# A change to a kernel

A Trainium2 kernel in raw Bass. Each change is traced through the code before it is run; then its result is given, and at the end why.

## The inputs

From the reference program:

~~~python
D_MODEL = 1024
BATCH = 1
SEQ = 256
DEPTH = 1
N_META = 16
CONV_DIM = 512
CONV_WIDTH = 31
N_HEADS = 8
QK_NOPE_DIM = 64
QK_ROPE_DIM = 32
QK_HEAD_DIM = QK_NOPE_DIM + QK_ROPE_DIM
V_HEAD_DIM = 64
Q_LORA_RANK = 256
KV_LORA_RANK = 128
ROPE_THETA = 10000.0
Q_BLOCK = 128
N_BRANCHES = 2
N_EXPERTS = 32
TOP_K = 4
D_FF = 1024
SWIGLU_LIMIT = 7.0
SWIGLU_ALPHA = 1.702
MOE_BLOCK = 256
NORM_EPS = 1e-6
NEG_INF = -1e30
COLS_CONV = 2 * CONV_DIM
COLS_Q = Q_LORA_RANK
COLS_KV = KV_LORA_RANK + QK_ROPE_DIM
COLS_GATE = N_BRANCHES * D_MODEL
IN_COLS = COLS_CONV + COLS_Q + COLS_KV + COLS_GATE
SPLITS = (COLS_CONV, COLS_CONV + COLS_Q, COLS_CONV + COLS_Q + COLS_KV)
kernel_name = 'hybrid_meta_conv_mla_moe_layer'
_drawn_inputs = setup_inputs
def setup_inputs(seed: int = 0) -> dict:
    key = jax.random.key(seed)
    ks = jax.random.split(key, 32)
    f32 = jnp.float32
    def w(k, shape, fan_in):
        return jax.random.normal(k, shape, f32) * (fan_in ** -0.5)
    def gain(k, shape):
        return 1.0 + 0.02 * jax.random.normal(k, shape, f32)
    def bias(k, shape, s=0.02):
        return s * jax.random.normal(k, shape, f32)
    Dp = DEPTH
    return {
        'x': jax.random.normal(ks[0], (BATCH, SEQ, D_MODEL), f32),
        'meta_tokens': jax.random.normal(ks[1], (N_META, D_MODEL), f32),
        'attn_norm_w': gain(ks[2], (Dp, D_MODEL)),
        'w_in': w(ks[3], (Dp, D_MODEL, IN_COLS), D_MODEL),
        'conv_dw_w': w(ks[4], (Dp, CONV_WIDTH, CONV_DIM), CONV_WIDTH),
        'conv_dw_b': bias(ks[5], (Dp, CONV_DIM)),
        'conv_ln_w': gain(ks[6], (Dp, CONV_DIM)),
        'conv_ln_b': bias(ks[7], (Dp, CONV_DIM)),
        'conv_pw2_w': w(ks[8], (Dp, CONV_DIM, D_MODEL), CONV_DIM),
        'q_a_norm_w': gain(ks[9], (Dp, Q_LORA_RANK)),
        'w_q_b': w(ks[10], (Dp, Q_LORA_RANK, N_HEADS * QK_HEAD_DIM), Q_LORA_RANK),
        'kv_a_norm_w': gain(ks[11], (Dp, KV_LORA_RANK)),
        'w_kv_b': w(ks[12], (Dp, KV_LORA_RANK, N_HEADS * (QK_NOPE_DIM + V_HEAD_DIM)), KV_LORA_RANK),
        'q_norm_w': gain(ks[13], (Dp, QK_HEAD_DIM)),
        'k_norm_w': gain(ks[14], (Dp, QK_HEAD_DIM)),
        'w_o_mla': w(ks[15], (Dp, N_HEADS * V_HEAD_DIM, D_MODEL), N_HEADS * V_HEAD_DIM),
        'gate_b': bias(ks[16], (Dp, COLS_GATE)),
        'w_out': w(ks[17], (Dp, D_MODEL, D_MODEL), D_MODEL),
        'ffn_norm_w': gain(ks[18], (Dp, D_MODEL)),
        'router_w': w(ks[19], (Dp, D_MODEL, N_EXPERTS), D_MODEL),
        'router_b': bias(ks[20], (Dp, N_EXPERTS), 0.01),
        'w_gate_up': w(ks[21], (Dp, N_EXPERTS, D_MODEL, 2 * D_FF), D_MODEL),
        'b_gate_up': bias(ks[22], (Dp, N_EXPERTS, 2 * D_FF)),
        'w_down': w(ks[23], (Dp, N_EXPERTS, D_FF, D_MODEL), D_FF),
        'b_down': bias(ks[24], (Dp, N_EXPERTS, D_MODEL)),
    }
def setup_inputs(seed=0):
    import zlib
    import numpy as np
    out = dict(_drawn_inputs(seed))
    spreads = {}
    factors = {'kv_a_norm_w': 3.008,
     'q_norm_w': 4.393,
     'k_norm_w': 3.296,
     'gate_b': 3.162,
     'b_gate_up': 5.309,
     'b_down': 6.093}
    for name, (base, spread) in spreads.items():
        noise = np.random.default_rng([zlib.crc32(name.encode()), seed]).standard_normal(out[name].shape)
        drawn = base * np.exp(spread * noise) if base else spread * noise
        out[name] = __import__('jax').numpy.asarray(drawn.astype(out[name].dtype))
    for name, factor in factors.items():
        out[name] = (out[name] * factor).astype(out[name].dtype)
    return out
~~~

## The kernel

This version passes the check below. Parts that the changes do not touch are left out, as marked.

~~~python
from contextlib import ExitStack
import numpy as np
import concourse.bass as bass
from concourse import mybir
F32 = mybir.dt.float32
BF16 = mybir.dt.bfloat16
I32 = mybir.dt.int32
U32 = mybir.dt.uint32
ALU = mybir.AluOpType
ACT = mybir.ActivationFunctionType
AX_X = mybir.AxisListType.X
P = 128
D = 1024
KD = D // P
# ... lines 15 to 21 left out
H = 8
NOPE, ROPE, VD = 64, 32, 64
# ... lines 24 to 29 left out
E = 32
BIAS_STEPS = 15
TOPK = 4
FF = 1024
SLOTS = 64
EXTRA = SEQ * TOPK // SLOTS
GC, GR = 4, 2
DC, DR = 2, 4
PER, RING10 = GC + DC, 10
ROUND = 5
SIDE = [0, 1, 0, 1, 2]
# ... lines 41 to 47 left out
def constants():
# ... lines 49 to 57 left out
    half = ROPE // 2
    inv = np.float32(10000.0) ** (-np.arange(half, dtype=np.float32) / np.float32(half))
    for col, first in [(C_RK, META), (C_RK + 32, META + 128), (C_RK + 64, 0), (C_RQ, META), (C_RQ + 32, META + 128)]:
# ... lines 61 to 68 left out
def bank_plan():
    plan, turns = {}, [[] for _ in range(8)]
    def add(job, bank, release, value):
        plan[job] = (bank, len(turns[bank]), (release, value))
        turns[bank].append(job)
# ... lines 74 to 89 left out
    for i, (job, release, value) in enumerate(order):
        add(job, i % 8, release, value)
# ... lines 92 to 105 left out
    for i, job in enumerate(OUT_PARTS):
        add(("ho",) + job, [0, 1, 2, 3, 4][i], "h1_ready", i + 1)
    for i, job in enumerate(OUT_PARTS):
        add(("ht",) + job, 7, "hT_ready" if i < 4 else "hT_last", i + 1 if i < 4 else 1)
    add(("lg", 0), 5, "logits_ready", 1)
# ... lines 111 to 117 stand in the diff
    if n == E - 1:
        return PER * n - 1 + c
    return PER * n - 2 + c if n else c
def down_piece(n, h):
    if n == E - 1:
        return PER * n + 4 + h
    if n == E - 2:
        return PER * n + 4 + 5 * h
    return PER * n + 8 + h
# ... lines 127 to 132 stand in the diff
    return ORDER[k]
def in_pairs(n, c):
    return n > 2 and (n > 3 or c >= GC) and n < (E - 2 if c < GC else E - 3)
def in_fours(k):
    n, c = ORDER[k]
    return 6 < n < E - 5 and c < GC and (k - c) % RING10 <= RING10 - GC
def loads_of():
    counts, table = [0] * RING10, {}
    for k in range(PER * E):
        slot, paired = k % RING10, in_pairs(*piece_number(k))
        if not (paired and slot % 2) and k not in ALONE:
            counts[slot] += 16
        table[k] = counts[slot]
        if paired and slot % 2:
            table[k - 1, "pair"] = counts[slot - 1]
    return table, counts
def piece_use(n, h):
    return down_piece(n, h) + 1
def layer(nc, a, out):
    plan, turns = bank_plan()
    ctx = ExitStack()
    with ctx:
        named = {}
        def sem(name):
            named[name] = ctx.enter_context(nc.semaphore(name))
            return named[name]
        GU, DN, W = 16384, 8192, 12248
        arena = ctx.enter_context(nc.sbuf_tensor("arena", [P, 2 * GU + DN + W], F32))
        psum = ctx.enter_context(nc.psum_tensor("psum", [P, 8, 512], F32))
        def words(at, n):
            return arena[:, at:at + n]
        def grid(at, x, y):
            return words(at, x * y).rearrange("p (x y) -> p x y", x=x)
        A0, D0, B0, W0 = 0, GU, GU + DN, 2 * GU + DN
        CHUNK = 4096
        slot_at = [CHUNK * s for s in range(RING10)]
        slot_gu = [grid(at, GR, 2 * FF) for at in slot_at]
# ... lines 170 to 173 left out
        RING = 6
# ... lines 175 to 210 left out
        WB = at
# ... lines 212 to 217 left out
        tmp = words(at, 2304)
        meta_sq = tmp[:, 0:D]
        prob = grid(at, 2, L); at += 2 * L
        sm = grid(at, 2, L); at += 2 * L
        probT = words(at, 4 * 3 * P).rearrange("p (b h k) -> p b h k", b=2, h=2); at += 4 * 3 * P
# ... lines 223 to 225 left out
        idle, ones_early, diag = words(WB, SEQ), words(WB + SEQ, P), grid(WB + SEQ + P, 3, P)
        hT = grid(WB, KD, P)
        mixT = grid(WB + 1024, KD, SEQ)
        h1 = grid(WB + 3072, 2, D)
        at = WB + 5248
        at += D
        bias_gu = words(at, FF).bitcast(BF16); at += FF
        ov_s = words(at, 320)
        rwt = grid(at, KD, E); at += KD * E
        ph_first = grid(at, 2, SLOTS); at += 2 * SLOTS
        tk = words(at, 512); at += 512
        wp = [grid(at, 2, P), grid(WB + 5248, 2, P), grid(at + 256, 2, P)]; at += 512
        ph = [grid(WB + 2048 + 2 * SLOTS * i, 2, SLOTS) for i in range(3)]
        pick = [words(at + 32 * i, 32).bitcast(BF16) for i in range(ROUND - 1)] + [words(WB + 5184, 32).bitcast(BF16)]; at += 128
        xe = [grid(at, KD, SLOTS), grid(WB + 5504, KD, SLOTS), grid(at + 512, KD, SLOTS)]; at += 1024
        sT = [grid(at, 2, P), grid(WB + 6016, 2, P), grid(at + 256, 2, P)]; at += 512
        fnw = words(at, KD); at += KD
        assert at <= W0 + W
        squares = xe[0].rearrange("p k s -> p (k s)")
        router_bias = tk[:, 384:384 + E]
        bias_dn = [words(W0 + C_MASK, 256).bitcast(BF16), tk[:, 128:384].bitcast(BF16)]
# ... lines 247 to 259 stand in the diff
        def cols(i, n):
            return small[:, i:i + n]
        ssx, rsx, knc, qnc, knr, qnr, hs = cols(0, 3), cols(3, 3), cols(6, 1), cols(7, 1), cols(8, 32), cols(40, 32), \
            cols(72, 24)
# ... lines 264 to 270 left out
        rankp, gate, maskt = (cols(i, 64).rearrange("p (t e) -> p t e", t=2) for i in (128, 192, 256))
        ovf = cols(320, 16)
        ove, ovb = cols(336, 16).bitcast(I32), cols(352, 16).bitcast(I32)
        bank_full = [sem(f"bank_full{b}") for b in range(8)]
        dve_step, act_step, pool_step = sem("dve_step"), sem("act_step"), sem("pool_step")
        in_ident, in_const, in_attn, in_rows, in_cols = (sem(n) for n in ("in_ident", "in_const", "in_attn", "in_rows", "in_cols"))
        in_x = [sem(f"in_x{t}") for t in range(3)]
        in_win = [sem(f"in_win{s}") for s in range(RING)]
        in_kv = sem("in_kv")
        in_wqb, in_wkvb, in_wo, in_pw2 = sem("in_wqb"), sem("in_wkvb"), sem("in_wo"), sem("in_pw2")
# ... lines 281 to 289 stand in the diff
                     "kraw_ready qraw_ready ksq_ready qsq_ready khvar_ready khroot_ready qhvar_ready qhroot_ready k_ready q_ready "
                     "kT_ready qT_ready max_ready exp_ready prob_ready probT_ready gT_ready gates_ready oT_ready conv_step "
# ... lines 292 to 298 stand in the diff
        S = type("Semaphores", (), named)
        block = ctx.enter_context(nc.Block())
        TR = [P, P, META]
        def places(t):
# ... lines 303 to 314 left out
        weights_gu, weights_dn = a["w_gate_up"][0], a["w_down"][0]
        def span(t):
            return META + P * (t + 1)
        def h1_row(t, k):
            return h1[:, t, :].rearrange("p (q j) -> p j q", j=KD)[:, k, :]
        @block.sync
        def _(sp):
            sp.dma_start(xpos[0:META, 2, :], a["meta_tokens"]).then_inc(in_x[2], 16)
            sp.dma_start(xpos[:, 0, :], x[0:P, :]).then_inc(in_x[0], 16)
            for half, landed in ((0, in_win[0]), (1, in_kv)):
                src = w_in.rearrange("(k p) c -> p k c", p=P)[:, 4 * half:4 * half + 4, COL_KV:COL_KV + KVL + ROPE]
                sp.dma_start(win[0][:, 4 * half:4 * half + 4, 0:KVL + ROPE], src).then_inc(landed, 16)
            sp.dma_start(xpos[:, 1, :], x[P:2 * P, :]).then_inc(in_x[1], 16)
            def load_win(i):
                slot, name = i % RING, pieces[i]
# ... lines 330 to 332 left out
                for to, frm, n in win_parts[name]:
                    sp.dma_start(win[slot][:, :, to:to + n], src[:, :, frm:frm + n]).then_inc(in_win[slot], 16)
            load_win(1)
            for src, row, n in [("conv_dw_b", R_DWB, 4), ("conv_ln_w", R_LNW, 4),
                                ("conv_ln_b", R_LNB, 4), ("q_a_norm_w", R_QA, 2), ("kv_a_norm_w", R_KVA, 1),
                                ("gate_b", R_GB, 16), ("ffn_norm_w", R_FFN, 8)]:
                sp.dma_start(rows[row:row + n, 0, :], a[src][0].rearrange("(r c) -> r c", c=P)
# ... lines 340 to 353 left out
            def load(e, piece, slot, words=None, landed=None):
                w = weights_gu if piece < GC else weights_dn
                src = w[e:e + 1] if isinstance(e, int) else w[bass.ds(e, 1)]
                if piece < GC:
                    if isinstance(e, int) and e == 0:
                        src = src[:, piece * GR * P:(piece + 1) * GR * P, :].rearrange("a (j p) f -> p (a j) f", j=GR)
                    else:
                        src = src.rearrange("a (p j) f -> p (a j) f", j=KD)[:, piece * GR:(piece + 1) * GR, :]
                else:
                    h = piece - GC
                    src = src.rearrange("a (p j) f -> p (a j) f", j=2 * DR)[:, h * DR:(h + 1) * DR, :]
                to = slot_gu[slot] if piece < GC else slot_dn[slot]
                if words:
                    width = 2 * FF if piece < GC else D
                    rows_in = slice(words[0] // width, -(-words[1] // width))
                    cols_in = slice(words[0] % width, (words[1] - 1) % width + 1)
                    to, src = to[:, rows_in, cols_in], src[:, rows_in, cols_in]
# ... lines 371 to 376 stand in the diff
                        sp.wait_ge(S.used, k - RING10 + 1)
                    load(*piece_number(k), k % RING10, EARLY_WORDS[k][i:i + 2], in_early[k] if value else None)
            def load_pair(e, piece, slot):
                w = weights_gu if piece < GC else weights_dn
                src = w[e:e + 1] if isinstance(e, int) else w[bass.ds(e, 1)]
                if piece < GC:
                    src = src.rearrange("a (p j) f -> p (a j) f", j=KD)[:, piece * GR:(piece + 2) * GR, :]
# ... lines 384 to 386 left out
                sp.dma_start(to[slot // 2], src).then_inc(in_slot[slot], 16)
            def load_four(e, slot):
                src = weights_gu[bass.ds(e, 1)] if not isinstance(e, int) else weights_gu[e:e + 1]
                sp.dma_start(quad_gu[slot], src.rearrange("a (p j) f -> p (a j) f", j=KD)).then_inc(in_slot[slot], 16)
            def load_last():
                src = weights_dn[E - 1].rearrange("(p j) f -> p j f", j=2 * DR)[:, DR:2 * DR, :]
                slot = (E * PER - 1) % RING10
                for j in range(DR):
                    sp.dma_start(slot_dn[slot][:, j, :], src[:, j, :]).then_inc(in_last[j], 16)
            def load_piece(k):
                load(*piece_number(k), k % RING10)
            sp.wait_ge(*piece_used["g", 3])
            load_piece(0)
            sp.wait_ge(*piece_used["g", 5])
            load_piece(1)
            sp.wait_ge(*piece_used["g", 7])
            for i in range(3):
                sp.dma_start(staged[E * i:E * (i + 1), 0:2 * FF], a["b_gate_up"][0]).then_inc(in_bias, 16)
                sp.dma_start(staged[E * i:E * (i + 1), 2 * FF:3 * FF], a["b_down"][0]).then_inc(in_bias, 16)
# ... lines 406 to 409 left out
            for t in range(2):
                sp.dma_start(h1[:, t, :], x[t * P:(t + 1) * P, :]).then_inc(in_res, 16)
            sp.dma_start(rwt, a["router_w"][0].rearrange("(k p) e -> p k e", p=P)).then_inc(in_router, 16)
            sp.dma_start(router_bias, a["router_b"][0].partition_broadcast(P)).then_inc(in_router, 16)
            load_piece(2)
            sp.wait_ge(S.ymix_ready, 4)
            load_piece(4)
            sp.wait_ge(S.mix_ready, 4)
# ... lines 418 to 427 stand in the diff
                    paired = in_pairs(e, piece)
                    if k in EARLY:
                        load_early(k)
                        continue
                    if in_fours(k):
                        if piece == 0:
                            sp.wait_ge(S.used, used + (k + GC - RING10))
                            load_four(expert + e, k % RING10)
                            sp.sem_inc(in_slot[k % RING10 + 2], 16)
                        continue
                    if paired and piece % 2:
                        continue
                    sp.wait_ge(S.used, used + (k + paired - RING10 + 1))
                    if k == down_piece(E - 2, 1):
                        load(e, piece, k % RING10, (0, 2 * D))
                        load(e, piece, k % RING10, (2 * D, 4 * D), in_late)
                    elif paired:
                        load_pair(expert + e, piece, k % RING10)
                    elif k < PER * E - 1:
                        load(expert + e, piece, k % RING10, landed=in_early[k] if k in ALONE else None)
                    else:
                        load_last()
            period, turns = ROUND * PER, (E - 2) // ROUND
            next_pieces(range(RING10, RING10 + period))
# ... lines 452 to 459 stand in the diff
                with sp.Fori(0, count) as j:
                    e = sp.value_load(ove[0:1, bass.ds(j, 1)], min_val=0, max_val=E - 1)
                    sp.wait_ge(S.used, PER * j + PER * E)
                    for piece in range(PER):
                        load(e, piece, GC + piece)
            for part in range(2):
                for t in range(2):
                    sp.wait_ge(S.fin_act if t else S.fin_dve, part + 1)
                    sp.dma_start(out[0, t * P:(t + 1) * P, part * 512:(part + 1) * 512], ysb[:, 2 * t + part, :]
# ... lines 469 to 471 left out
        def _(pool):
# ... lines 473 to 479 left out
            with nc.allow_non_contiguous_dma(reason="one value a partition"):
# ... lines 481 to 496 left out
            for level in range(3):
                rows_in = slice(0, E * (3 - level))
                for to, at, n in parts:
                    y = staged[rows_in, at:at + n]
                    if level:
                        nc.gpsimd.tensor_tensor(y, y, to[rows_in, :], ALU.subtract).then_inc(S.bias_step, 1)
                        done += 1
                if level:
                    pool.wait_ge(S.bias_step, done)
                for to, at, n in parts:
                    nc.gpsimd.tensor_copy(to[rows_in, :], staged[rows_in, at:at + n]).then_inc(S.bias_step, 1)
                    done += 1
                pool.wait_ge(S.bias_step, done)
            assert done == BIAS_STEPS
        @block.tensor
        def _(pe):
            mm = nc.tensor.matmul
            def fill(job):
                bank, turn, _ = plan[job]
                if turn:
                    release, value = plan[turns[bank][turn - 1]][2]
                    pe.wait_ge(named[release], value)
                return psum[:, bank, :]
            def filled(job, ins):
                ins.then_inc(bank_full[plan[job][0]], 1)
# ... lines 522 to 540 left out
            def project(b, piece, c0, m, n0, n):
                slot, value = piece_at[piece]
                pe.wait_ge(in_win[slot], value)
# ... lines 544 to 648 left out
            def gate_tile(s, first, last):
                b = fill(("gate", s)) if first == 0 else psum[:, plan["gate", s][0], :]
                slot, value = piece_at["g", s // 2]
                pe.wait_ge(in_win[slot], value)
# ... lines 653 to 661 left out
            def values(p):
# ... lines 663 to 669 left out
                for i in range(2):
                    mm(y[i][:, P:SEQ], v[:, 1, vh[i]], turned[i][:, 2 * P:3 * P], start=False, stop=False,
                       skip_group_check=True)
# ... lines 673 to 735 left out
            def router(t, first, last):
# ... lines 737 to 739 left out
                for k in range(first, last):
                    ins = mm(small_bank[:, LG[t]:LG[t] + E], hT[:, k, :], rwt[:, k, :], start=(t == 0 and k == 0),
                             stop=(k == KD - 1), skip_group_check=True)
                if last == KD:
                    filled(("lg", t), ins)
            def residual(t, c, first, last):
                mm(total(t, c)[:, first:last], ident, h1[:, t, c * 512 + first:c * 512 + last], start=(first == 0), stop=False,
                   skip_group_check=True)
# ... lines 748 to 760 left out
            fill(("rank", 0))
            mm(small_bank[:, RANK:RANK + E], tri, maskt[:, 0, :], start=False, stop=True, skip_group_check=True)
            filled(("rank", 0), mm(small_bank[:, RANK + E:RANK + 2 * E], ones, maskt[:, 0, :], start=False, stop=False,
                                   skip_group_check=True))
# ... lines 765 to 769 left out
            turn_state(OUT_PARTS[4])
            pe.wait_ge(S.hT_ready, 4)
            router(1, 4, 7)
            def gather_first(t, first, last):
# ... lines 774 to 782 stand in the diff
            gather_first(0, 0, KD)
            pe.wait_ge(S.mask_ready, 2)
# ... lines 785 to 793 stand in the diff
            G, U, X, Y = (psum[:, bank, :] for bank in range(4, 8))
            def gather(n, i):
                pe.wait_ge(S.built, n + 1)
                pe.wait_ge(S.sT_ready, n)
# ... lines 798 to 801 left out
                last.then_inc(S.gathered, 1)
# ... lines 803 to 806 left out
            def channels(y, half):
                return y.rearrange("p (q h r) -> p h q r", h=DC, r=DR)[:, half]
            def biases(n, p, first):
# ... lines 810 to 812 left out
                for half in range(2):
                    for o, b in ((0, G), (1, U)):
                        last = mm(b[64 * half:64 * half + 64, :], pick[p][0:PARTS, :],
                                  channels(bias_gu[0:PARTS, o * FF:(o + 1) * FF], half), start=first, stop=not first)
                return last
            def gate_up_part(i, c, piece, first=False, last_stops=True, parts=()):
                slot, loads, early = piece
                pe.wait_ge(in_slot[slot], loads)
                if early:
# ... lines 822 to 831 stand in the diff
                return last
            def gate_up(n, i, pieces, parts=()):
                pe.wait_ge(S.xe_ready, n + 1)
                for c in range(GC):
                    gate_up_part(i, c, pieces[c], parts=parts).then_inc(S.used, 1)
            def turn_act(n, b=Y):
# ... lines 838 to 842 left out
            def down_bias(p, b=Y):
                for c in range(2):
                    mm(b[64 * c:64 * c + 64, :], pick[p][0:PARTS, :], bias_dn[c][0:PARTS, :], start=True, stop=False)
            def down(n, p, pieces, halves=range(DC), b=Y, late=False):
# ... lines 847 to 849 left out
                for h in halves:
                    slot, loads, early = pieces[h]
                    pe.wait_ge(in_slot[slot], loads)
                    if early:
                        pe.wait_ge(*early)
                    for j in range(DR):
                        if late and j == DR // 2:
                            pe.wait_ge(in_late, 16)
                        for c in range(2):
                            last = mm(b[64 * c:64 * c + 64, :], aT[:, j, 64 * h:64 * h + 64],
                                      slot_dn[slot][:, j, c * 512:(c + 1) * 512], start=False,
                                      stop=(h == DC - 1 and j == DR - 1))
                    last.then_inc(S.used, 1)
# ... lines 863 to 884 left out
            def last_scatter(part, crossed):
                if crossed:
                    pe.wait_ge(S.pair_done, 2 * part + 2)
                for t in range(2):
                    c = 1 - t if crossed else t
                    last = mm(total(t, part)[:, 256 * c:256 * c + 256], sT[SIDE[0]][64 * c:64 * c + 64, t, :],
                              y_s[64 * c:64 * c + 64, 256 * part:256 * part + 256], start=False, stop=False,
                              skip_group_check=True)
# ... lines 893 to 895 left out
            def last_down(pieces):
# ... lines 897 to 904 left out
                last.then_inc(S.used, 1)
                for part in range(2):
# ... lines 907 to 916 left out
                    last.then_inc(S.used if part else S.down_half, 1)
# ... lines 918 to 922 left out
            per_turn = [48, 0] * (RING10 // 2)
            def landed(k, turn=0):
                early = (in_early[k], 16 * len(EARLY.get(k, [0, 0])) - 16) if k in in_early else None
                return k % RING10, loaded[k] + per_turn[k % RING10] * turn, early
            def gu_of(n, turn=0):
                return [landed(gate_up_piece(n, c), turn) for c in range(GC)]
            def dn_of(n, turn=0):
                return [landed(down_piece(n, h), turn) for h in range(DC)]
            free(4)
# ... lines 932 to 943 stand in the diff
                last = gate_up_part(first, c, gu_of(0)[c], first=True, last_stops=False,
                                    parts=[(0, 0), (0, FF)] if c == 0 else [(0, FF)])
                if c == GC - 1:
                    pe.wait_ge(S.bias_step, BIAS_STEPS)
                    last = biases(0, ROUND - 1, False)
# ... lines 949 to 954 stand in the diff
                turn(n, SIDE[u])
                turn_act(n - 1)
                gather(n + 1, after)
                down(n - 1, (u - 1) % ROUND, dn)
                biases(n + 1, (u + 1) % ROUND, True)
                scatter(n - 1, SIDE[u - 1])
            rounds = (E - 2) // ROUND
            with pe.Fori(0, rounds - 1) as it:
                for u in range(ROUND):
                    expert(ROUND * it + (1 + u), u, gu_of(1 + u, it), dn_of(u, it))
# ... lines 965 to 970 stand in the diff
            for c in range(GC):
                gate_up_part(SIDE[0], c, gu_of(E - 1)[c]).then_inc(S.used, 1)
                if c == 1:
                    turn(E - 1, SIDE[0])
            down(E - 2, ROUND - 1, dn_of(E - 2), halves=[1], late=True)
# ... lines 976 to 978 left out
            scatter(E - 2, SIDE[-1])
            last_down(dn_of(E - 1))
            pe.wait_ge(S.overflow_ready, 1)
            count = pe.value_load(ovni[0:1, :], min_val=0, max_val=EXTRA)
            with pe.If(count > 0):
                with pe.Fori(0, count) as j:
                    n = j + E
                    gather(n, 0)
                    pe.wait_ge(S.xe_ready, n + 1)
                    turn(n, 0)
                    pieces = [(GC + k, all_loads[GC + k] + 16 + 16 * j, None) for k in range(PER)]
# ... lines 990 to 992 left out
                    down(n, 0, pieces[GC:PER])
                    scatter_more(n, 0)
        @block.scalar
        def _(act):
            f = nc.scalar.activation
            def full(job):
                bank, turn, _ = plan[job]
                act.wait_ge(bank_full[bank], turn + 1)
                return psum[:, bank, :]
# ... lines 1002 to 1010 left out
            for i, t in enumerate((2, 0, 1)):
# ... lines 1012 to 1018 left out
                f(rsx[:, t:t + 1], ssx[:, t:t + 1], ACT.Sqrt, scale=1.0 / D, bias=eps).then_inc(S.xroot_ready, 1)
            def scales_out(i):
                at = slice(META + P, L) if i else slice(0, META + P)
                nc.scalar.copy(rs_row[:, at], full(("rs", i))[:, 0:at.stop - at.start]).then_inc(S.rs_ready, 1)
# ... lines 1023 to 1037 left out
            nc.scalar.copy(dw, b[:, 128:128 + TAPS * CT]).then_inc(S.par_ready, 1)
# ... lines 1039 to 1041 left out
            def conv_gate(j):
                if j >= 2:
                    act.wait_ge(S.convin_ready, j - 1)
                f(sig[:, j % 2, :], full(("cg", j))[:, 0:L], ACT.Sigmoid).then_inc(S.csig_ready, 1)
# ... lines 1046 to 1052 left out
            for t in range(3):
                for c in range(2):
# ... lines 1055 to 1058 left out
                    if t == 2:
                        nc.scalar.copy(v_heads[0:64, 0::2, :], b[0:64, 0::2, NOPE:NOPE + VD])
                        nc.scalar.copy(v_heads[64:P, 1::2, :], b[64:P, 1::2, NOPE:NOPE + VD]).then_inc(S.v_ready, 1)
                    else:
                        nc.scalar.copy(v_heads, b[:, :, NOPE:NOPE + VD]).then_inc(S.v_ready, 1)
# ... lines 1064 to 1091 left out
            def heads_out(j):
                nc.scalar.copy(oT[:, j, :], full(("ot", j))[:, 0:SEQ]).then_inc(S.oT_ready, 1)
# ... lines 1094 to 1096 left out
            for s in range(2 * H):
# ... lines 1098 to 1106 left out
                if t == 0:
                    nc.scalar.copy(turned[:, 0:P], b[:, 0:P]).then_inc(S.probT_ready, 1)
# ... lines 1109 to 1128 left out
            def square_sum(part):
                t, c, n = OUT_PARTS[part]
                act.wait_ge(S.h1_ready, part + 1)
                f(squares[:, 0:n], h1[:, t, c:c + n], ACT.Square, accum_out=ssq[:, part:part + 1]).then_inc(S.ssq_ready, 1)
            def turned_in(part):
                t, c, n = OUT_PARTS[part]
                b = full(("ht",) + OUT_PARTS[part])[:, 0:n]
                nc.scalar.copy(hT[:, c // P:(c + n) // P, :], b.rearrange("p (k n) -> p k n", n=P)).then_inc(S.hT_ready, 1)
            def root(t, part):
                act.wait_ge(S.ssq_ready, part + 1)
                act.wait_ge(S.rest_ready, 2 * t + 1)
                f(rsh[:, t:t + 1], ssq[:, part:part + 1], ACT.Sqrt, scale=1.0 / D, bias=rest[:, 2 * t:2 * t + 1]
# ... lines 1141 to 1148 left out
            full(("lg", 0))
            turned_in(2)
            square_sum(3)
            turned_in(3)
            square_sum(4)
            root(1, 4)
            load_table(ACT.Exp)
            for t in range(2):
# ... lines 1157 to 1162 stand in the diff
                nc.scalar.copy(sT[i], X[:, 0:2 * P].rearrange("p (t s) -> p t s", t=2)).then_inc(S.sT_ready, 1)
            def sigmoid(n):
                act.wait_ge(S.g_ready, n + 1)
                f(sg, g_s, ACT.Sigmoid, scale=ALPHA).then_inc(S.sg_ready, 1)
            def act_out(n, b=Y):
                act.wait_ge(S.aT_done, n + 1)
                nc.scalar.copy(aT, b.rearrange("p (c s) -> p c s", c=4)).then_inc(S.aT_ready, 1)
            def result_out(n, last_act=None, b=Y):
                if last_act is not None:
                    act.wait_ge(S.act_ready, last_act + 1)
                nc.scalar.copy(y_s, b).then_inc(S.y_ready, 1)
            turned_out(0, SIDE[-1])
            sigmoid(0)
            with act.Fori(0, (E - 2) // ROUND) as it:
                for u in range(ROUND):
                    n = ROUND * it + (1 + u)
                    turned_out(n, SIDE[u])
                    sigmoid(n)
                    act_out(n - 1)
                    act.wait_ge(S.used, PER * n + 4)
                    result_out(n - 1, n)
            act_out(E - 2)
            turned_out(E - 1, SIDE[0])
            sigmoid(E - 1)
            act.wait_ge(S.used, PER * E - 2)
            result_out(E - 2, E - 1)
            act_out(E - 1, X)
            for part in range(2):
                act.wait_ge(*((S.used, PER * E) if part else (S.down_half, 1)))
                at = slice(256 * part, 256 * part + 256)
                nc.scalar.copy(y_s[:, at], psum[:, 4 + part, 0:256]).then_inc(S.y_ready, 1)
            act.wait_ge(S.overflow_ready, 1)
            count = act.value_load(ovni[0:1, :], min_val=0, max_val=EXTRA)
            with act.If(count > 0):
                with act.Fori(0, count) as j:
# ... lines 1198 to 1201 left out
                    act.wait_ge(S.used, PER * n + PER)
                    result_out(n)
            for part in range(2):
                act.wait_ge(S.scattered if part else S.scattered0, count + E)
                nc.scalar.copy(ysb[:, 2 + part, :], psum[:, 2 + part, :]).then_inc(S.fin_act, 1)
        @block.vector
        def _(dve):
            chain = [0]
            tt, ts, stt = nc.vector.tensor_tensor, nc.vector.tensor_scalar, nc.vector.scalar_tensor_tensor
# ... lines 1211 to 1214 left out
            def full(job):
                bank, turn, _ = plan[job]
                dve.wait_ge(bank_full[bank], turn + 1)
                return psum[:, bank, :]
            def turned_in(job):
# ... lines 1220 to 1223 left out
                tt(rawT[:, 4 * c:4 * c + n, places(t)], b, w, ALU.mult).then_inc(S.raw_ready, 1)
# ... lines 1225 to 1244 left out
            nc.vector.tensor_copy(par[:, R_ATTN:R_ATTN + KD], full("pa")[:, 0:KD]).then_inc(S.pa_ready, 1)
# ... lines 1246 to 1256 left out
            tt(ckvn, full("ckv")[:, 0:L], rs_row, ALU.mult).then_inc(S.latent_ready, 1)
            tt(kpeT, full("kpe")[:, 0:L], rs_row, ALU.mult).then_inc(S.latent_ready, 1)
            dve.wait_ge(S.par_ready, 1)
            def conv_in(j):
                b = full(("ca", j))
                dve.wait_ge(S.csig_ready, j + 1)
                tt(hc[:, j, PAD:], b[:, 0:L], sig[:, j % 2, :], ALU.mult).then_inc(S.convin_ready, 1)
# ... lines 1264 to 1281 left out
            ts(rsb, full("ssk")[:, 0:L], 1.0 / KVL, EPS, ALU.mult, ALU.add).then_inc(S.lvar_ready, 1)
            ts(rsb2, full("ssq")[:, 0:SEQ], 1.0 / QL, EPS, ALU.mult, ALU.add).then_inc(S.lvar_ready, 1)
# ... lines 1284 to 1298 left out
            def rotary(y, tiles, nr, rope, sq_ready):
                n, half = tiles * H, ROPE // 2
# ... lines 1301 to 1328 left out
            tt(k_heads, k_heads, hs.unsqueeze(2).to_broadcast([P, 3 * H, HD]), ALU.mult).then_inc(S.k_ready, 1)
# ... lines 1330 to 1360 left out
            def channel_sum(y):
                link(tt(lnsum, y[:, 0:2, :], y[:, 2:4, :], ALU.add))
                tt(lnsum[:, 0, :], lnsum[:, 0, :], lnsum[:, 1, :], ALU.add).then_inc(S.lnsum_ready, 1)
# ... lines 1364 to 1376 left out
            ts(rsb2, full("lnvar")[:, 0:SEQ], 1.0 / CONV, EPS, ALU.mult, ALU.add).then_inc(S.lnvar_ready, 1)
            dve.wait_ge(S.lnroot_ready, 1)
            link(nc.vector.reciprocal(rsb2, rsb2))
            tt(acc, acc, rsb2.unsqueeze(1).to_broadcast([P, CT, SEQ]), ALU.mult).then_inc(S.lny_ready, 1)
# ... lines 1381 to 1399 left out
            def out_part(i):
                t, c, n = OUT_PARTS[i]
                y = h1[:, t, c:c + n]
                tt(y, full(("ho",) + OUT_PARTS[i])[:, 0:n], y, ALU.add).then_inc(S.h1_ready, 1)
# ... lines 1404 to 1406 left out
            def scores_of(t):
# ... lines 1408 to 1411 left out
                nc.vector.max(v8[:, t, :], logits[:, t, :]).then_inc(S.logits_ready, 1)
                dve.wait_ge(S.logits_ready, t + 1)
# ... lines 1414 to 1425 left out
            def gates(t):
# ... lines 1427 to 1430 left out
                ts(gate[:, t, :], gate[:, t, :], inv4[:, t:t + 1], None, ALU.mult).then_inc(S.gate_ready, 1)
# ... lines 1432 to 1439 left out
            def build_rest(e, i, p, base):
# ... lines 1441 to 1445 left out
                nc.vector.tensor_copy(pick[p], sel[:, col].to_broadcast([P, SLOTS])).then_inc(S.built, 1)
            def build(e, i, p, base):
                for t in range(2):
                    build_rows(e, i, t, base)
                build_rest(e, i, p, base)
            G, U, X = psum[:, 4, :], psum[:, 5, :], psum[:, 6, :]
            def rows_out(i, first, last, fnw=fnw, b=X):
                n = last - first
                return tt(xe[i][:, first:last, :], b[:, first * SLOTS:last * SLOTS].rearrange("p (k s) -> p k s", k=n),
                          fnw[:, first:last].unsqueeze(2).to_broadcast([P, n, SLOTS]), ALU.mult)
            counts = ov_s[:, 0:E]
            def rows_of(n, i):
                dve.wait_ge(S.gathered, n + 1)
                rows_out(i, 0, KD).then_inc(S.xe_ready, 1)
            def activations(n, used, after=None, first=False):
                dve.wait_ge(S.used, used)
                ts(g_s, G, LIMIT, None, ALU.min).then_inc(S.g_ready, 1)
                if not first:
                    dve.wait_ge(S.aT_done, n)
                ts(a_s, U, LIMIT, -LIMIT, ALU.min, ALU.max).then_inc(S.a_step, 1)
                if first:
                    rows_of(1, after)
                dve.wait_ge(S.g_ready, n + 1)
                dve.wait_ge(S.a_step, 2 * n + 1)
                stt(a_s, a_s, 1.0, g_s, ALU.add, ALU.mult).then_inc(S.a_step, 1)
                dve.wait_ge(S.a_step, 2 * n + 2)
                dve.wait_ge(S.sg_ready, n + 1)
                tt(a_s, a_s, sg, ALU.mult).then_inc(S.act_ready, 1)
                if after is not None and not first:
                    rows_of(n + 1, after)
# ... lines 1476 to 1484 left out
            first = SIDE[-1]
# ... lines 1486 to 1489 left out
            nc.vector.tensor_copy(hT[:, 7, :], full(("ht",) + OUT_PARTS[4])[:, 0:P]).then_inc(S.hT_last, 1)
            scores_of(1)
            bounds(1)
            placed(1)
            build_first(1)
            gates(0)
# ... lines 1496 to 1509 stand in the diff
            for b in range(3):
                last = ts(valid[:, 32 * b:32 * b + 32], counts, float(SLOTS * (b + 1)), None, ALU.is_gt)
            link(last)
            nc.vector.tensor_tensor_scan(place, ones[:, 0:96], valid, 0.0, ALU.mult, ALU.add)
            tt(code, valid, iota[:, 0:96], ALU.mult)
# ... lines 1515 to 1519 left out
            link(ts(turns2, ovf, 64.0, None, ALU.is_ge))
            link(tt(turns1, turns1, turns2, ALU.add))
            link(ts(turns2, turns1, float(SLOTS), float(SLOTS + 1), ALU.mult, ALU.add))
            link(stt(ovf, turns1, -32.0, ovf, ALU.mult, ALU.add))
# ... lines 1524 to 1535 stand in the diff
            with dve.If(count > 0):
                with dve.Fori(0, count) as j:
                    e = dve.value_load(ove[0:1, bass.ds(j, 1)], min_val=0, max_val=E - 1)
                    base = dve.value_load(ovb[0:1, bass.ds(j, 1)], min_val=0, max_val=256 - SLOTS + 1)
                    dve.wait_ge(S.used, PER * j + PER * E)
                    build(e, 0, 0, base)
# ... lines 1542 to 1551 stand in the diff
def kernel(**inputs):
    import concourse.bacc as bacc
    from concourse.bass_utils import run_bass_kernel_spmd
    nc = bacc.Bacc("TRN2", target_bir_lowering=False, num_devices=1)
    arrays = {f"in_{name}": np.ascontiguousarray(inputs[name]) for name in _INS}
# ... lines 1557 to 1559 left out
    out = nc.dram_tensor("out_y", (1, SEQ, D), F32, kind="ExternalOutput").ap()
# ... lines 1561 to 1563 left out
~~~

## The check

Each version is built for the chip and then run in the instruction-level simulator with its race detector on. The run must end, and the outputs must be finite and agree with the reference within bounds. A version can fail by a data race, a semaphore race, a deadlock, NaN or inf, wrong values, a read of memory that it has not written, or a refusal by the build. The simulator fills memory that was never written with NaN and refuses most reads of bytes that still belong to an earlier tile.

## Change 1, to the kernel above

~~~diff
--- before.py
+++ after.py
@@ -111,7 +111,6 @@
     add(("rank", 0), 5, "rank_ready", 1)
     add(("lg", 1), 5, "logits_ready", 2)
     add(("rank", 1), 5, "rank_ready", 2)
-    add("cnt", 7, "cnt_ready", 1)
     add(("xe", 0), 4, "xe_half", 1)
     return plan, turns
 def gate_up_piece(n, c):
@@ -127,6 +126,7 @@
 ORDER = {gate_up_piece(n, c): (n, c) for n in range(E) for c in range(GC)}
 ORDER.update({down_piece(n, h): (n, GC + h) for n in range(E) for h in range(DC)})
 EARLY = {RING10: [1, 2, None], **{RING10 + i: [2 + i, None] for i in range(1, 2 * GC)}}
+AHEAD = RING10 + 3
 EARLY_WORDS = {k: [0, 1024, 2048, 4096] if k == RING10 else [0, 2048, 4096] for k in EARLY}
 ALONE = [gate_up_piece(3, 3)]
 def piece_number(k):
@@ -247,13 +247,13 @@
         PARTS = 3 * E
         staged = words(slot_at[3], 3 * D)
         at = WB
+        first_row = words(WB, 2 * FF)
         g_s = words(at, 512); at += 512
         aT = grid(at, 4, P); at += 512
         a_s = words(at, 512); at += 512
         y_s = words(at, 512); at += 512
         sg = y_s
         ysb = grid(slot_at[2], 4, 512)
-        x_end = words(slot_at[3], D)
         ident, ones = const[:, C_ID:C_ID + P], const[:, C_ONE:C_ONE + P]
         tri, iota = const[:, C_TRI:C_TRI + P], const[:, C_IOTA:C_IOTA + 257]
         sel = const[:, C_SEL:C_SEL + E]
@@ -281,9 +281,9 @@
         in_norm = sem("in_norm")
         in_wout, in_res, in_router, in_bias = sem("in_wout"), sem("in_res"), sem("in_router"), sem("in_bias")
         in_slot = [sem(f"in_slot{i}") for i in range(RING10)]
-        in_end = sem("in_end")
         in_last = [sem(f"in_last{j}") for j in range(DR)]
         in_late = sem("in_late")
+        in_first_row = sem("in_first_row")
         in_early = {k: sem(f"in_early{k}") for k in list(EARLY) + ALONE}
         for name in ("cols_clear pads_clear zero_clear pa_ready par_ready meta_ready xss_ready xroot_ready root_turned raw_ready raw_act diag_ready rs_ready hn_ready "
                      "squares latent_ready lvar_ready lroot_ready lat_ready csig_ready convin_ready v_ready "
@@ -292,7 +292,7 @@
                      "lnsum_ready lncent_ready lnsq_ready lnvar_ready lnroot_ready lny_ready silu_ready ymix_ready mix_ready "
                      "h1_ready ssq_ready rest_ready h1root_ready hT_ready hT_last "
                      "router_ready logits_ready bound_ready exp_done mask_ready rank_ready place_ready "
-                     "cnt_ready gate_ready overflow_ready bias_step used built gathered "
+                     "cnt_ready counted seeded gathered_mid gate_ready overflow_ready bias_step used built gathered "
                      "part_used xe_half xe_ready turned sT_ready g_ready a_step sg_ready act_ready aT_done aT_ready y_ready scattered0 scattered "
                      "down_half pair_done fin_act fin_dve stored").split():
             sem(name)
@@ -371,6 +371,8 @@
                 sp.dma_start(to, src).then_inc(landed or in_slot[slot], 16)
             def load_early(k):
                 for i, value in enumerate(EARLY[k]):
+                    if k == AHEAD and value:
+                        continue
                     if value:
                         sp.wait_ge(S.part_used, value)
                     else:
@@ -418,10 +420,13 @@
             for k in (5, 6, 7):
                 load_piece(k)
             sp.wait_ge(S.bias_step, BIAS_STEPS)
-            load_piece(3)
+            load(0, 3, 3, (2 * FF, 4 * FF))
+            load(*piece_number(AHEAD), AHEAD % RING10, EARLY_WORDS[AHEAD][0:2], in_early[AHEAD])
             for k in (8, 9):
                 sp.wait_ge(S.h1_ready, 3 if k == 8 else 5)
                 load_piece(k)
+            sp.wait_ge(S.logits_ready, 2)
+            sp.dma_start(first_row, weights_gu[0, 3 * GR * P:(3 * GR + 1) * P, :]).then_inc(in_first_row, 16)
             def next_pieces(ks, used=0, expert=0):
                 for k in ks:
                     e, piece = piece_number(k)
@@ -452,8 +457,6 @@
             with sp.Fori(0, turns - 2) as it:
                 next_pieces(range(RING10 + period, RING10 + 2 * period), period * it, ROUND * it)
             next_pieces(range(RING10 + period * (turns - 1), PER * E))
-            sp.wait_ge(S.used, piece_use(E - 3, DC - 1))
-            sp.dma_start(x_end, x[0:P, :]).then_inc(in_end, 16)
             sp.wait_ge(S.overflow_ready, 1)
             count = sp.value_load(ovni[0:1, :], min_val=0, max_val=EXTRA)
             with sp.If(count > 0):
@@ -774,9 +777,9 @@
                 if first == 0:
                     pe.wait_ge(S.place_ready, t + 1)
                 for k in range(first, last):
-                    bank = fill(("xe", 0)) if t == 0 and k == 0 else psum[:, 4 if k < GR else 6, :]
+                    bank = fill(("xe", 0)) if t == 0 and k == 0 else psum[:, 4 if k < GR else 6 if k < 2 * GR else 7, :]
                     ins = mm(bank[:, k * SLOTS:(k + 1) * SLOTS], h1[:, t, k * P:(k + 1) * P], ph_first[:, t, :],
-                             start=(t == 0 and k in (0, GR)), stop=(t == 1), skip_group_check=True)
+                             start=(t == 0 and k in (0, GR, 2 * GR)), stop=(t == 1), skip_group_check=True)
                 return ins
             pe.wait_ge(S.hT_last, 1)
             router(1, 7, KD)
@@ -785,9 +788,9 @@
             fill(("rank", 1))
             filled(("rank", 1), mm(small_bank[:, RANK + E:RANK + 2 * E], tri, maskt[:, 1, :], start=False, stop=True,
                                    skip_group_check=True))
-            residual(1, 1, 0, 512)
+            residual(1, 1, 384, 512)
             filled(("xe", 0), gather_first(1, 0, GR))
-            gather_first(1, GR, KD).then_inc(S.gathered, 1)
+            gather_first(1, GR, 2 * GR).then_inc(S.gathered_mid, 1)
             def free(bank):
                 release, value = plan[turns[bank][-1]][2]
                 pe.wait_ge(named[release], value)
@@ -822,10 +825,13 @@
                     pe.wait_ge(*early)
                 for j in range(GR):
                     k = GR * c + j
+                    row = slot_gu[slot][:, j, :]
+                    if first and k == KD - GR:
+                        pe.wait_ge(in_first_row, 16)
+                        row = first_row
                     for o, b in ((0, G), (FF, U)):
                         for half in range(2):
-                            last = mm(b[64 * half:64 * half + 64, :], xe[i][:, k, :],
-                                      channels(slot_gu[slot][:, j, o:o + FF], half),
+                            last = mm(b[64 * half:64 * half + 64, :], xe[i][:, k, :], channels(row[:, o:o + FF], half),
                                       start=(k == 0 and first), stop=(k == KD - 1 and last_stops))
                         if (j, o) in parts:
                             last.then_inc(S.part_used, 1)
@@ -932,12 +938,9 @@
             free(5)
             first = SIDE[-1]
             for c in range(GC):
-                if c == 2:
-                    residual(1, 0, 0, 512)
-                    b = fill("cnt")[:, 0:E]
-                    mm(b, ones, maskt[:, 0, :], start=True, stop=False)
-                    filled("cnt", mm(b, ones, maskt[:, 1, :], start=False, stop=True))
-                pe.wait_ge(*((S.xe_half, 1) if c == 0 else (S.xe_ready, 1)))
+                if c == 1:
+                    gather_first(1, 2 * GR, KD).then_inc(S.gathered, 1)
+                pe.wait_ge(*((S.xe_half, c + 1) if c < 2 else (S.xe_ready, 1)))
                 if c == GC - 1:
                     pe.wait_ge(S.built, 1)
                     turn(0, first)
@@ -949,6 +952,7 @@
                 last.then_inc(S.used, 1)
             gather(1, SIDE[0])
             biases(1, 0, True)
+            pe.wait_ge(S.seeded, 4)
             def expert(n, u, gu, dn):
                 after = SIDE[(u + 1) % ROUND]
                 gate_up(n, SIDE[u], gu, [(0, FF)] if u == 0 else [])
@@ -965,6 +969,10 @@
             for u in range(ROUND):
                 n = ROUND * (rounds - 1) + 1 + u
                 expert(n, u, gu_of(n), dn_of(n - 1))
+            b = Y[:, 0:E]
+            mm(b, ones, maskt[:, 0, :], start=True, stop=False)
+            mm(b, ones, maskt[:, 1, :], start=False, stop=True).then_inc(S.counted, 1)
+            pe.wait_ge(S.cnt_ready, 1)
             turn_act(E - 2)
             down(E - 2, ROUND - 1, dn_of(E - 2), halves=[0])
             pe.wait_ge(S.xe_ready, E)
@@ -1157,6 +1165,12 @@
                 act.wait_ge(S.bound_ready, t + 1)
                 y = tk[:, E * t:E * (t + 1)]
                 f(y, y, ACT.Exp, bias=tk[:, 124 + t:125 + t]).then_inc(S.exp_done, 1)
+            for t in range(2):
+                for c in range(2):
+                    n = 384 if t and c else 512
+                    if t and c:
+                        act.wait_ge(S.gathered_mid, 1)
+                    nc.scalar.copy(psum[:, 2 * t + c, 0:n], h1[:, t, 512 * c:512 * c + n]).then_inc(S.seeded, 1)
             X, Y = psum[:, 6, :], psum[:, 7, :]
             def turned_out(n, i):
                 act.wait_ge(S.turned, n + 1)
@@ -1496,14 +1510,23 @@
             dve.wait_ge(in_norm, 16)
             natural = par[:, R_FFN:R_FFN + KD]
             rows_out(first, 0, GR, natural, full(("xe", 0))).then_inc(S.xe_half, 1)
-            dve.wait_ge(S.gathered, 1)
-            rows_out(first, GR, KD, natural).then_inc(S.xe_ready, 1)
+            dve.wait_ge(S.gathered_mid, 1)
+            rows_out(first, GR, 2 * GR, natural).then_inc(S.xe_half, 1)
             gates(1)
             dve.wait_ge(S.gate_ready, 2)
             build_rest(0, first, ROUND - 1, 0)
             build(1, SIDE[0], 0, 0)
-            nc.vector.tensor_copy(counts, full("cnt")[:, 0:E]).then_inc(S.cnt_ready, 1)
+            dve.wait_ge(S.gathered, 1)
+            rows_out(first, 2 * GR, KD, natural, psum[:, 7, :]).then_inc(S.xe_ready, 1)
             activations(0, GC, SIDE[0], first=True)
+            with dve.Fori(0, (E - 2) // ROUND) as it:
+                for u in range(ROUND):
+                    after = SIDE[(u + 1) % ROUND]
+                    build(ROUND * it + (2 + u), after, (u + 1) % ROUND, 0)
+                    n = ROUND * it + (1 + u)
+                    activations(n, PER * n + 2, after)
+            dve.wait_ge(S.counted, 1)
+            nc.vector.tensor_copy(counts, psum[:, 7, 0:E]).then_inc(S.cnt_ready, 1)
             valid, place = ov_s[:, 32:128], ov_s[:, 128:224]
             code = ov_s[:, 224:320]
             dve.wait_ge(S.cnt_ready, 1)
@@ -1524,12 +1547,6 @@
             nc.vector.tensor_copy(ove, ovf)
             nc.vector.tensor_copy(ovb, turns2)
             nc.vector.tensor_copy(ovni, ovn).then_inc(S.overflow_ready, 1)
-            with dve.Fori(0, (E - 2) // ROUND) as it:
-                for u in range(ROUND):
-                    after = SIDE[(u + 1) % ROUND]
-                    build(ROUND * it + (2 + u), after, (u + 1) % ROUND, 0)
-                    n = ROUND * it + (1 + u)
-                    activations(n, PER * n + 2, after)
             activations(E - 1, PER * (E - 1) + 3)
             dve.wait_ge(S.overflow_ready, 1)
             count = dve.value_load(ovni[0:1, :], min_val=0, max_val=EXTRA)
@@ -1542,10 +1559,9 @@
                     dve.wait_ge(S.gathered, j + E + 1)
                     rows_out(0, 0, KD).then_inc(S.xe_ready, 1)
                     activations(j + E, PER * j + PER * E + GC)
-            dve.wait_ge(in_end, 16)
             for part in range(2):
                 dve.wait_ge(S.scattered if part else S.scattered0, count + E)
-                tt(ysb[:, part, :], psum[:, part, :], x_end[:, 512 * part:512 * (part + 1)], ALU.add).then_inc(S.fin_dve, 1)
+                nc.vector.tensor_copy(ysb[:, part, :], psum[:, part, :]).then_inc(S.fin_dve, 1)
 _INS = ["x", "meta_tokens", "attn_norm_w", "w_in", "conv_dw_w", "conv_dw_b", "conv_ln_w", "conv_ln_b", "conv_pw2_w",
         "q_a_norm_w", "w_q_b", "kv_a_norm_w", "w_kv_b", "q_norm_w", "k_norm_w", "w_o_mla", "gate_b", "w_out",
         "ffn_norm_w", "router_w", "router_b", "w_gate_up", "b_gate_up", "w_down", "b_down"]
~~~

### Trace

1. The hunks, in order.
- `bank_plan` drops job `"cnt"` from bank 7.
- `AHEAD = 13` is added.
- `first_row = words(WB, 2 * FF)` is added and `x_end` (slot 3) is removed.
- Semaphores `in_first_row`, `counted`, `seeded` and `gathered_mid` come in; `in_end` goes.
- `load_early` skips the first part of k=13.
- SP loads only row 1 of piece 3, loads half of piece 13 ahead, and later loads `first_row`. The `x_end` DMA goes.
- `gather_first` sends k=4..7 to bank 7. `residual(1, 1, ...)` shrinks to columns 384:512.
- `gate_up_part` reads `first_row` for k=6 of the first expert.
- The first-expert loop loses `residual(1, 0, ...)` and the count, and gains the second half of the gather.
- PE waits `seeded` 4, and counts in bank 7 after the experts.
- ACT copies h1 into banks 0..3.
- DVE splits `rows_out` in three, moves the overflow arithmetic behind its loop, and ends with plain copies.

2. Piece 3 of expert 0. `load(0, 3, 3, (2 * FF, 4 * FF))` is words 2048..4096 at width 2048. `rows_in` is slice(1, 2) and `cols_in` is 0:2048, so row j=1 (k=7) is loaded. It adds 16 to `in_slot[3]`, and k=3 expects 16. The missing row k=6 is weight rows 768..895. `3 * GR * P` is 768 and `(3 * GR + 1) * P` is 896, in the same "(j p)" layout. In `gate_up_part`, k=6 occurs at c=3, j=0, where `row = first_row` follows `pe.wait_ge(in_first_row, 16)`; j=1 resets `row`. The replacement is exact.

3. Does the early load of piece 13 break slot 3? `gate_up_piece(2, 3)` is 6*2-2+3 = 13, slot 3, words 0..2048, which is row 0. Expert 0 no longer reads row 0. `staged` uses 3072 words of slot 3, but both DMAs follow `sp.wait_ge(S.bias_step, BIAS_STEPS)`. In `load_early(13)` the list is [5, None]. The 5 is skipped; None waits `used` 4 and loads words 2048..4096 into `in_slot[3]`, making 32. `landed` asks 16 of `in_early[13]`, which one DMA supplies. `part_used` still reaches 5 at c=3, so k=14's value 6 remains right.

4. Who else uses WB..WB+2048? By this stage that range is hT (1024 words), the first 1024 of mixT, and later g_s, aT, a_s and y_s. `ph` starts at WB+2048, just past it. SP waits `logits_ready` 2. That comes from `nc.vector.max` on the second logits, behind bank 5's `("lg", 1)`, hence behind `router(1, 7, KD)`, the last reader of hT. The mixT readers ended before `h1_ready` 5. The first later writer is `ts(g_s, G, ...)` after `dve.wait_ge(S.used, used)` with 4, and the fourth `used` follows all c=3 matmuls. sg, a_s and aT come after that. Scratch in left-out DVE lines cannot be read here; no printed line between the two points writes there.

5. Bank 7 in the first gather. Its previous job is the transpose of `OUT_PARTS[4]`, read by DVE before `hT_last`, for which PE waits. k=4, t=0 has start=True and clears the bank's bits; k=5..7 then overwrite. t=1 comes at c=1, and nothing starts a group in bank 7 in between, so it accumulates. Columns are 256..512, and `rows_out(first, 2 * GR, KD, natural, psum[:, 7, :])` reads b[:, 256:512]. Bank 6 holds k=2,3, bank 4 holds k=0,1; `start` lists 0, 2 and 4, one per bank.

6. Could that split deadlock? PE increments `gathered_mid`, runs c=0 after `xe_half` 1, then finishes bank 7 and increments `gathered` before waiting `xe_half` 2. DVE writes `xe_half` 2 after `gathered_mid`, builds experts 0 and 1, waits `gathered` 1 and raises `xe_ready`. c=2 and c=3 wait `xe_ready` 1. There is no cycle. `turn(0, first)` at c=3 reuses bank 6 after DVE read it (`xe_half` 2), and `turn_act(0)` reuses bank 7 after `xe_ready` 1.

7. Seeding from ACT. The Trainium skill's PSUM page says ScalarE writes neither set nor clear the has_written bits, so a start=False matmul adds only where an earlier matmul left the bit set. Are they set? Banks 0..3 last held the `"ho"` outputs. `OUT_PARTS` itself is left out, but the uses of `hT[:, 7, :]` for part 4 and of 384 fit widths 512, 512, 512, 384 and 128, the last in bank 4. So banks 0..2 are fully set, and bank 3 on columns 0..384. Columns 384..512 of bank 3 get `residual(1, 1, 384, 512)` with start False: clear bits, so it overwrites and sets them. ACT writes only n=384 there. The seed survives on every column.

8. Ordering of the seeding. ACT has passed `h1_ready` 5 in `square_sum(4)`, so DVE's bank reads and h1 writes are over. For bank 3 it waits `gathered_mid`, which PE raises after the residual; the skill's TensorE page states that matmuls complete in program order. The first `scatter` is in `expert(1)`, after `pe.wait_ge(S.seeded, 4)`. No printed PE line touches banks 0..2 in that time. ACT's wait needs PE only up to `gathered_mid`, and of ACT its inputs (masks, places) need only work that precedes the seeding. No cycle forms.

9. The result values. Formerly banks 0 and 1 held the mixer product and x was added at the end; now they hold h1 = x + product, so `tensor_copy` suffices. Removing `in_end` leaves no remaining waiter. `ysb` is in slot 2 and each part is written after all scatters into its banks, as its `scattered0` or `scattered` wait shows.

10. The late count. PE runs it after `expert(30)`, whose `scatter(29)` consumes y_s taken from Y; its wait is in a left-out line. DVE waits `counted`, copies counts, raises `cnt_ready`, and PE then does `turn_act(E - 2)`. DVE's last loop trip needs `gathered` 32, which PE gives in `expert(30)` before the count. Again no cycle. start=True then False adds the two masks. `counts` and `code` lie in `ov_s`, over rwt and part of `ph_first`, both dead long before. `ones` was already read by DVE after the bias copies in the old order, so the overlay on C_MASK does not hit it. maskt is in `small`, and no printed line rewrites it.

11. Does moving the `link` calls behind a loop upset their static count? The loop body printed uses `built`, `a_step` and `g_ready`; `build_rows` is left out. The overflow result is needed only at the end: SP, PE and ACT wait `overflow_ready` after their last expert work, and DVE computes it before `activations(E - 1, ...)`, without needing them. Semaphores grow by a net three.

12. Weighing. No fault was found. The riskiest access is ACT's seed of banks 0..3, closed by `pe.wait_ge(S.seeded, 4)` and ACT's wait for `gathered_mid`, together with the residual on columns 384..512; next is `first_row`, closed by the `logits_ready` 2 wait and `used` 4. Remaining doubt lies in left-out scratch uses. The forecast is that the version passes.

Verdict before the run: it passes the check (chance of passing: 85 in 100).

### Result

The version passed the check.

## Why change 1 passed

A near version failed with a data race:

~~~text
PsumBankConflict: PSUM bank conflict (core 0): Activation WRITE(psum) and the earlier PE WRITE(psum) both use PSUM bank 3, partitions 0-31, and nothing orders them: the earlier instruction is PE instruction #543 and engine Activation is only synchronized with PE instructions through #533.
Prior Instruction I-1280 :  PE Matmult out=[dt.float32@psum_set+1920:[[4096, 128], [1, 128]]] in=[dt.float32@arena_set+47614:[[53208, 128], [1, 128]], dt.float32@arena_set+40960:[[53208, 128], [1, 128]]] start_tensor_calc=False stop_tensor_calc=False tile_size=(128, 128) tile_position=(0, 0) 
[cut]
~~~

From that version to this one:

~~~diff
--- before.py
+++ after.py
@@ -778,7 +778,7 @@
                     pe.wait_ge(S.place_ready, t + 1)
                 for k in range(first, last):
-                    bank = fill(("xe", 0)) if t == 0 and k == 0 else psum[:, 4 if k < GR else 6, :]
+                    bank = fill(("xe", 0)) if t == 0 and k == 0 else psum[:, 4 if k < GR else 6 if k < 2 * GR else 7, :]
                     ins = mm(bank[:, k * SLOTS:(k + 1) * SLOTS], h1[:, t, k * P:(k + 1) * P], ph_first[:, t, :],
-                             start=(t == 0 and k in (0, GR)), stop=(t == 1), skip_group_check=True)
+                             start=(t == 0 and k in (0, GR, 2 * GR)), stop=(t == 1), skip_group_check=True)
                 return ins
             pe.wait_ge(S.hT_last, 1)
@@ -1169,4 +1169,6 @@
                 for c in range(2):
                     n = 384 if t and c else 512
+                    if t and c:
+                        act.wait_ge(S.gathered_mid, 1)
                     nc.scalar.copy(psum[:, 2 * t + c, 0:n], h1[:, t, 512 * c:512 * c + n]).then_inc(S.seeded, 1)
             X, Y = psum[:, 6, :], psum[:, 7, :]
@@ -1516,5 +1518,5 @@
             build(1, SIDE[0], 0, 0)
             dve.wait_ge(S.gathered, 1)
-            rows_out(first, 2 * GR, KD, natural).then_inc(S.xe_ready, 1)
+            rows_out(first, 2 * GR, KD, natural, psum[:, 7, :]).then_inc(S.xe_ready, 1)
             activations(0, GC, SIDE[0], first=True)
             with dve.Fori(0, (E - 2) // ROUND) as it:
~~~

The easiest place to break was ACT's seeding of bank 3. PE runs `residual(1, 1, 384, 512)` there shortly before `gather_first(1, GR, 2 * GR).then_inc(S.gathered_mid, 1)`, while ACT copies columns 0..384 of that bank.

The columns are disjoint, but the Trainium skill's PSUM page says two engines on one bank and 32-partition quadrant collide whichever addresses they touch. `act.wait_ge(S.gathered_mid, 1)` keeps it right: the increment sits on a later matmul, and the TensorE page says matmuls complete in program order, so the residual has ended.

The near version lacked that wait; its other differing lines concern banks 6 and 7, not bank 3. Its message names an Activation write and PE instruction #543 on bank 3, with ACT synchronized only through #533. The PE output starts at `psum_set+1920`, which is 3 * 512 + 384, with 128 columns: the residual. The cut message does not print the ACT instruction, but the `nc.scalar.copy` with t = 1 and c = 1 is the only printed ACT write to bank 3, and the added wait stands just before it.

The values hold too. The PSUM page says ScalarE writes leave the has_written bits alone. In bank 3, by the inferred widths, the output product set them on columns 0..384 and the residual on the rest, so later `start=False` scatters add to h1. The kernel before the change had no ACT seeding.

The trace in hindsight. The forecast was right. Step 8 decided it: it closed ACT against the bank 3 residual through `gathered_mid` and matmul order, the protection whose absence the near run reports. Step 7 supplied the accumulate bits.

Step 7 inferred the `OUT_PARTS` widths, step 10 leaned on a left-out wait before `scatter` and on the old order for `ones`, and steps 4 and 11 on left-out DVE lines. The pass settles those doubts for the simulator only; a chip was not run.

To carry over. When a copy on another engine takes over part of a PSUM bank and 32-partition quadrant that TensorE still writes, check for a wait that covers that write, such as one on a matmul after it, even where the columns are disjoint. Check also that every seeded column has its has_written bit set by an earlier matmul.
